# A change to a kernel

A Trainium2 kernel in raw Bass. Each change is traced through the code before it is run; then its result is given, and at the end why.

## The inputs

From the reference program:

~~~python
D_MODEL = 1024
BATCH = 1
SEQ = 512
DEPTH = 1
N_META = 16
D_CONV_GRP = D_MODEL
CONV_WIDTH = 3
CONV_HEADS = 8
SSD_HEADS = 16
SSD_HEAD_DIM = 64
D_SSD = SSD_HEADS * SSD_HEAD_DIM
SSD_GROUPS = 4
D_STATE = 128
SSD_CONV = 4
CHUNK = 128
D_MIX = D_CONV_GRP + D_SSD
SSD_XBC = D_SSD + 2 * SSD_GROUPS * D_STATE
D_IN_PROJ = 3 * D_CONV_GRP + D_SSD + SSD_XBC + SSD_HEADS
N_EXPERTS = 32
TOP_K = 4
D_FF = D_MODEL
SWIGLU_ALPHA = 1.702
SWIGLU_LIMIT = 7.0
MOE_BLOCK = 128
EPS = 1e-5
kernel_name = "hymba_conv_ssd_moe_layer"
_drawn_inputs = setup_inputs
def setup_inputs(seed: int = 0) -> dict:
    key = jax.random.key(seed)
    ks = jax.random.split(key, 24)
    f32 = jnp.float32
    nrm = lambda k, shp, s: jax.random.normal(k, shp, f32) * s
    dt = jnp.exp(jax.random.uniform(ks[9], (DEPTH, SSD_HEADS), f32)
                 * (jnp.log(0.1) - jnp.log(0.001)) + jnp.log(0.001))
    return {
        "x": nrm(ks[0], (BATCH, SEQ, D_MODEL), 1.0),
        "meta_tokens": nrm(ks[1], (N_META, D_MODEL), 1.0),
        "norm_mix_w": 1.0 + nrm(ks[2], (DEPTH, D_MODEL), 0.02),
        "w_in": nrm(ks[3], (DEPTH, D_MODEL, D_IN_PROJ), D_MODEL ** -0.5),
        "conv_short_w": nrm(ks[4], (DEPTH, CONV_WIDTH, D_CONV_GRP), CONV_WIDTH ** -0.5),
        "conv_norm_w": 1.0 + nrm(ks[5], (DEPTH, D_CONV_GRP), 0.02),
        "ssd_conv_w": nrm(ks[6], (DEPTH, SSD_CONV, SSD_XBC), SSD_CONV ** -0.5),
        "ssd_conv_b": nrm(ks[7], (DEPTH, SSD_XBC), 0.01),
        "ssd_dt_bias": dt + jnp.log(-jnp.expm1(-dt)),
        "ssd_a_log": jnp.log(jax.random.uniform(ks[8], (DEPTH, SSD_HEADS), f32, 1.0, 16.0)),
        "ssd_d": 1.0 + nrm(ks[10], (DEPTH, SSD_HEADS), 0.1),
        "ssd_norm_w": 1.0 + nrm(ks[11], (DEPTH, D_SSD), 0.02),
        "w_out": nrm(ks[12], (DEPTH, D_MIX, D_MODEL), D_MIX ** -0.5),
        "norm_ffn_w": 1.0 + nrm(ks[13], (DEPTH, D_MODEL), 0.02),
        "router_w": nrm(ks[14], (DEPTH, D_MODEL, N_EXPERTS), D_MODEL ** -0.5),
        "router_b": nrm(ks[15], (DEPTH, N_EXPERTS), 0.01),
        "w_gate_up": nrm(ks[16], (DEPTH, N_EXPERTS, D_MODEL, 2 * D_FF), D_MODEL ** -0.5),
        "b_gate_up": nrm(ks[17], (DEPTH, N_EXPERTS, 2 * D_FF), 0.01),
        "w_down": nrm(ks[18], (DEPTH, N_EXPERTS, D_FF, D_MODEL), D_FF ** -0.5),
        "b_down": nrm(ks[19], (DEPTH, N_EXPERTS, D_MODEL), 0.01),
        "norm_final_w": 1.0 + nrm(ks[20], (D_MODEL,), 0.02),
    }
def setup_inputs(seed=0):
    import zlib
    import numpy as np
    out = dict(_drawn_inputs(seed))
    spreads = {}
    factors = {'b_gate_up': 8.0, 'b_down': 8.0, 'norm_final_w': 2.946}
    for name, (base, spread) in spreads.items():
        noise = np.random.default_rng([zlib.crc32(name.encode()), seed]).standard_normal(out[name].shape)
        drawn = base * np.exp(spread * noise) if base else spread * noise
        out[name] = __import__('jax').numpy.asarray(drawn.astype(out[name].dtype))
    for name, factor in factors.items():
        out[name] = (out[name] * factor).astype(out[name].dtype)
    return out
~~~

## The kernel

This version passes the check below. Parts that the changes do not touch are left out, as marked.

~~~python
from contextlib import ExitStack
import numpy as np
import concourse.bass as bass
from concourse import mybir
F32 = mybir.dt.float32
F32R = mybir.dt.float32r
BF16 = mybir.dt.bfloat16
I32 = mybir.dt.int32
U32 = mybir.dt.uint32
ALU = mybir.AluOpType
ACT = mybir.ActivationFunctionType
AX_X = mybir.AxisListType.X
ds = bass.ds
P = 128
D = 1024
KC = D // P
META = 16
SEQ = 512
LEN = META + SEQ
TT = SEQ // P
# ... lines 21 to 24 left out
EXPERTS, TOPK = 32, 4
EPS = 1e-5
ALPHA, LIMIT = 1.702, 7.0
BLOCK = 96
# ... lines 29 to 35 stand in the diff
LANES, LANE = 4, 32
GRANULES = BLOCK // LANE
QUARTER = D // LANES
FF_HALF = 512
FF_LANE = FF_HALF // LANES
# ... lines 41 to 51 left out
class Steps:
    def __init__(self, eng, sem):
        self.eng, self.sem, self.before, self.n = eng, sem, 0, 0
    def done(self, ins):
        ins.then_inc(self.sem, 1)
        self.n += 1
    def settled(self):
        self.eng.wait_ge(self.sem, self.before + self.n)
    def enter(self, i, per):
        self.start, self.per = self.before + self.n, per
        self.before, self.n = i * per + self.start, 0
    def leave(self, times):
        assert self.n == self.per, (self.n, self.per)
        self.before, self.n = self.start + self.per * times, 0
def build(nc, xT_d, xrow_d, par_d, wdt_d, win_d, wout_d, rows_d, rw_d, rb_d, moe_d, bgu_d, bd_d, out_d):
    ctx = ExitStack()
    with ctx:
        def sem(name):
            return ctx.enter_context(nc.semaphore(name))
        def sb(name, shape, dt=F32):
            return ctx.enter_context(nc.sbuf_tensor(name, shape, dt))
        acs_d = nc.dram_tensor("acs_scratch", [TT, HEADS, P], F32).ap()
# ... lines 74 to 80 stand in the diff
        with nc.sbuf_tensor("reg_vcs", [P, (2 + 2 * KC) * SEQ], F32) as reg_vcs:
            pass
        moe_f = sb("moe_f", [P, (2 + 2 * KC) * SEQ])
# ... lines 84 to 89 left out
        reg_x = sb("reg_x", [P, 2 * D])
        reg_b = sb("reg_b", [P, 2 * D])
        reg_tq = sb("reg_tq", [P, 2 * 532 + 2 * LEN])
        reg_t, reg_q = reg_tq[:, 0:2 * 532], reg_tq[:, 2 * 532:]
        def slot(s):
            return ring[:, s * PIECE:(s + 1) * PIECE] if s < SLOTS else ring2[:, (s - SLOTS) * PIECE:(s - SLOTS + 1) * PIECE]
        def view(region, at, *shape):
            n = int(np.prod(shape))
            v = region[:, at:at + n]
            if len(shape) == 2:
                v = v.rearrange("p (a b) -> p a b", a=shape[0])
            if len(shape) == 3:
                v = v.rearrange("p (a b c) -> p a b c", a=shape[0], b=shape[1])
            return v
# ... lines 104 to 109 left out
        xdt = view(reg_x, 0, HEADS, HD)
        xw = view(reg_x, D, HEADS, HD)
        b_tok = view(reg_b, 0, GROUPS, P)
        cb_m = view(reg_b, 512, GROUPS, P)
        state = view(reg_b, D, HEADS, HD)
# ... lines 115 to 122 left out
        score = view(ring, 4 * PIECE, HEADS, P)
        acs_b = view(ring, 5 * PIECE, HEADS, P)
        pk, t1, t2, t3 = (view(reg_cs, LEN * (KC + n), LEN) for n in range(4))
        pad_tile = view(reg_cs, LEN * (KC + 4), EXPERTS * CAPACITY * 2 // P).bitcast(I32)
        h2 = view(late_a, 0, TT, D)
        w_ffn, w_fin = view(reg_k, 0, D), view(reg_k, D, D)
        x_res = view(reg_x, 0, 2, D)
        n2b = view(reg_b, 0, 2, D)
        n2T = view(reg_v, 0, KC, P)
        junk = view(late_a, 5824, D)
        onehot = view(late_a, 4096, TT * TOPK, EXPERTS)
        posb = view(late_a, 4608, TT, EXPERTS)
        picked = view(late_a, 4736, TOPK, EXPERTS)
        logit = view(late_a, 4864, EXPERTS)
        flag = view(late_a, 4928, EXPERTS, BLOCKS_MAX - 1)
        cum = view(late_a, 5120, EXPERTS * (BLOCKS_MAX - 1))
# ... lines 139 to 145 stand in the diff
        xT = view(moe_f, 1792, KC, BLOCK)
# ... lines 147 to 153 stand in the diff
        dtk = sb("dtk", [P, (TT + 1) * 80])
        dec = sb("dec", [P, HEADS])
# ... lines 156 to 170 left out
        top_i = sb("top_i", [P, 8], U32)
        top_f = sb("top_f", [P, 8])
        gates = sb("gates", [P, TT * TOPK])
        small = sb("small", [P, 8])
        cnt = sb("cnt", [P, EXPERTS])
        pos_f = sb("pos_f", [P, TT * TOPK])
        pos_i = sb("pos_i", [P, TT * TOPK], U32)
        val = sb("val", [P, TT * TOPK * 2], I32)
        more_f = sb("more_f", [P, 4])
        more_i = sb("more_i", [P, 4], I32)
        blocks = sb("blocks", [P, 2 * LIST + 6], I32)
# ... lines 182 to 188 stand in the diff
        w_in = [sem(f"w_in{s}") for s in range(PIECES)]
        consts = sem("consts")
# ... lines 191 to 208 left out
        x_res_in, out_done, h2_ready, h2_ss, n2_ready, n2_out = (
            [sem("x_res_in0"), sem("x_res_in1")], sem("out_done"), sem("h2_ready"), sem("h2_ss"), sem("n2_ready"),
# ... lines 211 to 216 left out
        idx_in, idx_moved, x_in, xT_ready, lane_ready = (
            sem("idx_in"), sem("idx_moved"), sem("x_in"), sem("xT_ready"), sem("lane_ready"))
        bias_in, up_raw, bias_ready = sem("bias_in"), sem("up_raw"), sem("bias_ready")
# ... lines 220 to 231 stand in the diff
        A_TILES, A_ITER = 4, XBC_TILES // 4
        B_TILES, B_USES = 6, 8
# ... lines 234 to 237 left out
        FREE_C = 1 + XBC_TILES // 2 + 4 * TT
        FREE0 = 1 + XBC_TILES // 2
# ... lines 240 to 245 stand in the diff
        def pair(k, hf, n):
            return bank[:, 2 * (k % 2) + hf, 0:n]
# ... lines 248 to 251 left out
        def _(sp):
# ... lines 253 to 261 left out
            def hold(sem, value):
                sp.wait_ge(sem, value)
                sp.sem_inc(sp_passed, 1)
            with sp.Fori(1, A_ITER) as i:
                for s in range(2):
                    hold(wl_ready, i * A_TILES - 1 + s)
                    sp.dma_start(slot(s)[:, 0:KC * 256], win_d[ds(2 * i + s, 1)]).then_inc(w_in[s], 16)
            def second(i, waits):
                for s in range(3):
                    if waits:
                        hold(wl_ready, WT_B + (i * B_TILES - B_TILES) + 4 + s)
# ... lines 273 to 293 left out
            def wout(r, s):
                sp.dma_start(slot(s)[:, 0:2 * D], wout_d[r]).then_inc(w_in[s], 16)
# ... lines 296 to 306 left out
                wout(r, WOUT_SLOT[r])
            sp.wait_ge(tile_done, TD_C + KC)
# ... lines 309 to 314 stand in the diff
                    sp.dma_start(x_res[:, m % 2, :], xrow_d[(m + 2) * P:(m + 3) * P, :]).then_inc(x_res_in[m % 2], 16)
                if m == 2:
                    for n in range(8):
                        sp.wait_ge(wout_used, 4 + n + 1)
                        if n < 2:
                            wout(n, n)
                        else:
# ... lines 322 to 327 stand in the diff
            sp.dma_start(blocks[0:1, 2 * EXPERTS:2 * LIST],
                         list_d.rearrange("(o q) t -> o (q t)", o=1)).then_inc(list_in, 16)
            def pieces(j, e):
                for q in range(PIECES):
                    hold(piece_used, j * PIECES + (q + 1 - PIECES))
# ... lines 333 to 336 left out
            n_blocks = sp.value_load(blocks[0:1, 2 * LIST + 4:2 * LIST + 5], min_val=EXPERTS, max_val=LIST - 1)
            with sp.If(n_blocks > EXPERTS):
# ... lines 339 to 357 stand in the diff
            sp.wait_ge(out_out, 16 * TT)
        @block.gpsimd
        def _(pool):
            steps = Steps(pool, pool_steps)
            g = nc.gpsimd
            steps.done(g.memset(ones[:, :], 1.0))
            steps.done(g.memset(ident[:, :], 0.0))
# ... lines 365 to 371 stand in the diff
                            pattern=[[-1, P]], channel_multiplier=1).then_inc(consts, 1)
            g.affine_select(out=mask[:, :], in_=mask[:, :], compare_op=ALU.is_ge, fill=0.0, base=0,
                            pattern=[[1, P]], channel_multiplier=-1).then_inc(consts, 1)
            g.affine_select(out=lt_bf[:, :], in_=ones_bf[:, :], compare_op=ALU.is_gt, fill=0.0, base=0,
                            pattern=[[1, P]], channel_multiplier=-1).then_inc(consts, 1)
            for t, pattern, base in ((iota_e, [[1, EXPERTS]], 0), (iota_cap, [[CAPACITY, EXPERTS]], 0),
                                     (blk_base, [[CAPACITY, EXPERTS], [BLOCK, BLOCKS_MAX - 1]], BLOCK),
                                     (blk_expert, [[1, EXPERTS], [0, BLOCKS_MAX - 1]], 0)):
                g.iota(t[:, :], pattern=pattern, base=base, channel_multiplier=0,
                       allow_small_or_imprecise_dtypes=True).then_inc(consts, 1)
            g.iota(qcol[:, :], pattern=[[1, 1]], base=1, channel_multiplier=1,
# ... lines 383 to 389 stand in the diff
            pool.dma_start(table_d.rearrange("(p r) t -> p (r t)", p=P), pad_tile).then_inc(table_filled, 16)
            def hold(*waits):
                for sem, value in waits:
                    pool.wait_ge(sem, value)
                pool.sem_inc(pool_passed, 1)
            pool.wait_ge(xbc_ready, XBC_TILES)
            g.tensor_copy(chunk, xbc[:, :, META:META + P]).then_inc(chunk_ready, 1)
            with pool.Fori(1, TT) as i:
# ... lines 398 to 409 stand in the diff
                                         in_=val[:, 2 * c:2 * c + 2], in_offset=None).then_inc(table_out, 16)
            steps.settled()
            pool.wait_ge(table_out, 16 * TT * TOPK)
# ... lines 413 to 425 stand in the diff
                                         in_offset=bass.IndirectOffsetOnAxis(
                                             ap=idx_next[:, 2 * n:2 * n + 1].bitcast(U32), axis=0),
# ... lines 428 to 462 stand in the diff
            a = nc.scalar
            for c in range(KC):
# ... lines 465 to 471 left out
            for c in range(KC):
                act.wait_ge(norm_ready, c + 1)
                a.copy(n_hi[:, c, :], nT[:, c, :]).then_inc(nh_ready, 1)
            def split(n, done, s, t, here=None):
# ... lines 476 to 479 left out
                a.copy(w_hi[:, n % 2, :], slot(s)[:, t * KC * P:(t + 1) * KC * P]).then_inc(wh_ready, 1)
# ... lines 481 to 486 left out
            steps.settled()
# ... lines 488 to 510 left out
            a.copy(b_tok[0:META, :, :].rearrange("p g n -> p (g n)"), bank[0:META, 6, :]).then_inc(meta_b, 1)
            with act.Fori(0, TT) as i:
# ... lines 513 to 527 left out
                a.copy(b_tok.rearrange("p g n -> p (g n)"), bank[:, 6, :]).then_inc(b_ready, 1)
# ... lines 529 to 571 left out
            def root(m):
                act.wait_ge(h2_ready, m + 1)
                a.activation(junk, h2[:, m, :], ACT.Square, accum_out=small[:, m:m + 1]).then_inc(h2_ss, 1)
                act.wait_ge(rs_raw, GROUPS + 1 + m)
                a.activation(small[:, m:m + 1], small[:, m:m + 1], ACT.Sqrt).then_inc(rs_root, 1)
            def route(m):
                act.wait_ge(n2T_done, m + 1)
                act.wait_ge(logit_done, m)
                a.copy(n2T.rearrange("p c t -> p (c t)"),
                       bank[:, 2 * m:2 * m + 2, :].rearrange("p a b -> p (a b)")).then_inc(n2T_ready, 1)
                act.wait_ge(top_ready, m + 1)
                a.activation(gates[:, m * TOPK:(m + 1) * TOPK], top[:, 0:TOPK], ACT.Exp, bias=small[:, 4:5],
# ... lines 584 to 591 left out
            route(3)
            act.wait_ge(gmT_done, 1)
# ... lines 594 to 609 stand in the diff
                a.activation(junk, o_sb[m], ACT.Square, accum_out=small[:, m:m + 1]).then_inc(h2_ss, 1)
                act.wait_ge(o_ms, m + 1)
                a.activation(small[:, m:m + 1], small[:, m:m + 1], ACT.Sqrt).then_inc(rs_root, 1)
        @block.vector
        def _(dve):
# ... lines 615 to 617 left out
            def rooted(base=None):
                roots[0] += 1
                dve.wait_ge(rs_root, roots[0] if base is None else base)
# ... lines 621 to 623 left out
            for hf in range(2):
                v.tensor_scalar(t1[:, hf * HALF:(hf + 1) * HALF], pair(hf, 0, HALF), 1.0 / D, EPS, ALU.mult, ALU.add
                                ).then_inc(free[hf], 1)
            rooted()
            steps.done(v.reciprocal(t1, t1))
            steps.settled()
            dve.wait_ge(par_in, 32)
            for c in range(KC):
                v.scalar_tensor_tensor(nT[:, c, :], nT[:, c, :], col("norm_mix", c), t1, ALU.mult, ALU.mult
# ... lines 633 to 652 left out
            dve.wait_ge(consts, 1)
# ... lines 654 to 657 left out
            dve.wait_ge(consts, 2)
            for c in range(TT + 1):
                lo, hi = (0, META) if c == 0 else (META + (c - 1) * P, META + c * P)
                v.tensor_tensor_scan(t2[0:HEADS, lo:hi], ones[0:HEADS, 0:hi - lo], t1[0:HEADS, lo:hi], 0.0,
                                     ALU.mult, ALU.add).then_inc(acs_ready, 1)
            dve.wait_ge(wend_e, 5)
            v.tensor_tensor(pk[32:32 + HEADS, :], t3[0:HEADS, :], pk[0:HEADS, :], ALU.mult).then_inc(pk_ready, 1)
            v.tensor_copy(pk[64:64 + HEADS, :], t2[0:HEADS, :]).then_inc(pk_ready, 1)
            with dve.Fori(0, A_ITER) as i:
                steps.enter(i, 3 * A_TILES)
                for t in range(A_TILES):
# ... lines 669 to 671 left out
                    steps.done(v.tensor_scalar(conv_acc[:, 0:LEN], stage[:, 0:LEN], tap(0),
                                               par[:, ds(i * A_TILES + t + PAR["ssd_bias"], 1)], ALU.mult, ALU.add))
                    for k in range(1, 4):
                        steps.settled()
                        ins = v.scalar_tensor_tensor(conv_acc[:, 0:LEN], stage[:, k:k + LEN], tap(k),
                                                     conv_acc[:, 0:LEN], ALU.mult, ALU.add)
# ... lines 678 to 687 left out
            v.tensor_tensor(xw[0:META, :, :], bank[0:META, 4:6, :].rearrange("p a (h d) -> p (a h) d", d=HD),
                            dtk[0:META, 32:48].unsqueeze(2).to_broadcast([META, HEADS, HD]), ALU.mult).then_inc(meta_x, 1)
            dve.wait_ge(meta_done, 1)
# ... lines 691 to 697 stand in the diff
                steps.enter(i, 12)
                def freed(n):
# ... lines 700 to 706 left out
                def head_norms(i, gated=None):
# ... lines 708 to 712 left out
                    steps.settled()
                    for t in range(2):
                        yc = y_turns[:, ds(i * 2 + t, 1), :].rearrange("p o l -> p (o l)")
                        v.scalar_tensor_tensor(yc, yc, par[:, ds(i * 2 + (t + PAR["conv_norm"] - 2), 1)],
                                               sqb[:, t, 0:SEQ], ALU.mult, ALU.mult).then_inc(yc_ready, 1)
# ... lines 718 to 723 left out
                steps.done(v.tensor_tensor(cb_m, bank[:, 7, :].rearrange("p (g l) -> p g l", g=GROUPS),
                                           mask[:, :].unsqueeze(1).to_broadcast([P, GROUPS, P]), ALU.mult))
# ... lines 726 to 758 left out
                def gate_conv(k, t):
                    dve.wait_ge(tile_done, used(k))
                    steps.settled()
                    v.tensor_tensor(y_conv[:, ds(i * 2 + t, 1), :].rearrange("p o l -> p (o l)"), v_sb[:, t, :],
                                    pair(k, 0, SEQ), ALU.mult).then_inc(free[k % 2], 1)
# ... lines 764 to 776 left out
                v.tensor_tensor(state.rearrange("p h d -> p (h d)"), state.rearrange("p h d -> p (h d)"),
                                bank[:, 6:8, :].rearrange("p a b -> p (a b)"), ALU.add).then_inc(state_ready, 1)
# ... lines 779 to 789 left out
            def group_norm(g):
# ... lines 791 to 797 left out
                for t in range(2):
                    v.scalar_tensor_tensor(y_ssd[:, 2 * g + t, :], y_ssd[:, 2 * g + t, :], col("ssd_norm", 2 * g + t),
                                           sq[:, 0, 0:SEQ], ALU.mult, ALU.mult).then_inc(ys_ready, 1)
            dve.wait_ge(y_free, TT)
            for k in range(KC):
# ... lines 803 to 807 left out
                v.tensor_tensor(y_ssd[:, k, :], y_ssd[:, k, :], z_sb[:, k % 2, :], ALU.mult).then_inc(yz_ready, 1)
# ... lines 809 to 813 left out
            def residual(m):
                dve.wait_ge(out_done, m + 1)
                dve.wait_ge(x_res_in[m % 2], 16 * (m // 2 + 1))
                v.tensor_tensor(h2[:, m, :], x_res[:, m % 2, :], bank[:, 2 * m:2 * m + 2, :].rearrange("p a b -> p (a b)"),
                                ALU.add).then_inc(h2_ready, 1)
                dve.wait_ge(h2_ss, m + 1)
                v.tensor_scalar(small[:, m:m + 1], small[:, m:m + 1], 1.0 / D, EPS, ALU.mult, ALU.add).then_inc(rs_raw, 1)
                rooted()
                steps.done(v.reciprocal(small[:, m:m + 1], small[:, m:m + 1]))
                steps.settled()
# ... lines 824 to 827 left out
                v.scalar_tensor_tensor(n2b[:, m % 2, :], h2[:, m, :], small[:, m:m + 1], w_ffn, ALU.mult, ALU.mult
                                       ).then_inc(n2_ready, 1)
            def choose(m):
                dve.wait_ge(logit_done, m + 1)
                dve.wait_ge(router_in, 32)
                steps.done(v.tensor_tensor(logit, bank[:, 2 * m, 0:EXPERTS], rb[:, :], ALU.add))
                steps.settled()
                steps.done(v.max(top[:, :], logit))
                steps.settled()
                v.tensor_scalar(small[:, 4:5], top[:, 0:1], -1.0, None, ALU.mult).then_inc(top_ready, 1)
                steps.done(v.max_index(top_i[:, :], top[:, :], logit))
                steps.settled()
                steps.done(v.tensor_copy(top_f[:, :], top_i[:, :]))
                steps.settled()
                for k in range(TOPK):
                    ins = v.tensor_scalar(onehot[:, m * TOPK + k, :], iota_e[:, :], top_f[:, k:k + 1], None, ALU.is_equal)
                steps.done(ins)
                steps.settled()
                steps.done(v.tensor_reduce(logit, onehot[:, m * TOPK:(m + 1) * TOPK, :].rearrange("p k e -> p e k"),
                                           AX_X, ALU.add))
                steps.settled()
                v.tensor_copy(m_bf[:, m * EXPERTS:(m + 1) * EXPERTS], logit).then_inc(m_ready, 1)
                dve.wait_ge(gate_e, m + 1)
                steps.done(v.reciprocal(small[:, 6:7], small[:, 5:6]))
# ... lines 852 to 857 stand in the diff
                steps.settled()
                steps.done(v.tensor_tensor(picked, onehot[:, m * TOPK:(m + 1) * TOPK, :],
                                           posb[:, m, :].unsqueeze(1).to_broadcast([P, TOPK, EXPERTS]), ALU.mult))
                steps.settled()
                pm = pos_f[:, m * TOPK:(m + 1) * TOPK]
                steps.done(v.tensor_reduce(pm, picked, AX_X, ALU.add))
                steps.settled()
                v.tensor_copy(pos_i[:, m * TOPK:(m + 1) * TOPK], pm).then_inc(pos_ready, 1)
# ... lines 866 to 878 left out
            steps.settled()
# ... lines 880 to 882 left out
            steps.settled()
            flags = flag.rearrange("p e b -> p (e b)")
            steps.done(v.memset(hit, 1.0))
            steps.settled()
# ... lines 887 to 908 left out
            dve.sem_inc(gm_ready, 1)
            def x_transposed(n):
                dve.wait_ge(x_in, n * (16 * GRANULES))
                v.transpose(xT.rearrange("p b (g r) -> p g b r", g=GRANULES),
                            xg.rearrange("p g (b r) -> p g b r", r=LANE)).then_inc(xT_ready, 1)
            dve.sem_inc(gu_free, 2)
            dve.wait_ge(bias_in, 16)
            up_bias = bias.rearrange("p (n k b) -> p n k b", k=2, b=FF_BLOCKS)[:, :, 1, :]
            v.tensor_scalar(up_bias, up_bias, 1.0, None, ALU.add).then_inc(bias_ready, 1)
# ... lines 918 to 920 left out
            n_blocks = dve.value_load(blocks[0:1, 2 * LIST + 4:2 * LIST + 5], min_val=EXPERTS, max_val=LIST - 1)
            with dve.Fori(0, n_blocks) as j:
                e = dve.value_load(blocks[0:1, ds(2 * j + 1, 1)], min_val=0, max_val=EXPERTS - 1)
                def swiglu(h):
                    gu = bank[:, 2 * h:2 * h + 2, :].rearrange("p a b -> p (a b)")[:, 0:GRANULES * 2 * FF_LANE]
# ... lines 926 to 928 left out
                    dve.wait_ge(piece_used, j * PIECES + (4 * h + 4))
                    v.transpose(glu.rearrange("p b (g r) -> p g b r", g=GRANULES), gate).then_inc(gate_raw, 1)
                    dve.wait_ge(gate_raw, j * 2 + h + 1)
                    for b in range(FF_BLOCKS):
                        ins = v.tensor_scalar(glu[:, b, :], glu[:, b, :], bias_col(0, b), LIMIT, ALU.add, ALU.min)
                    ins.then_inc(glu_ready, 1)
                    v.transpose(up.rearrange("p b (g r) -> p g b r", g=GRANULES), lin).then_inc(gu_free, 1)
                    dve.wait_ge(gu_free, j * 2 + h + 3)
                    for b in range(FF_BLOCKS):
                        ins = v.tensor_scalar(up[:, b, :], up[:, b, :], bias_col(1, b), 1.0 - LIMIT, ALU.add, ALU.max)
# ... lines 939 to 941 left out
                    v.scalar_tensor_tensor(up, up, 1.0 + LIMIT, glu, ALU.min, ALU.mult).then_inc(lin_ready, 1)
                    dve.wait_ge(lin_ready, j * 2 + h + 1)
                    dve.wait_ge(sig_ready, j * 2 + h + 1)
                    v.tensor_tensor(act_h[h], up, sig, ALU.mult).then_inc(act_ready, 1)
# ... lines 946 to 971 stand in the diff
                v.tensor_scalar(small[:, m:m + 1], small[:, m:m + 1], 1.0 / D, EPS, ALU.mult, ALU.add).then_inc(o_ms, 1)
                if m + 1 < TT:
# ... lines 974 to 976 left out
                steps.settled()
                v.scalar_tensor_tensor(o_sb[m], o_sb[m], small[:, m:m + 1], w_fin, ALU.mult, ALU.mult
                                       ).then_inc(o_ready, 1)
        @block.tensor
        def _(pe):
            mm = nc.tensor.matmul
            def wtile(s, c, t):
                return slot(s)[:, (t * KC + c) * P:(t * KC + c + 1) * P]
            def mm3(out, n, c, first, width):
                for m, (w, x) in enumerate(((w_hi, n_hi), (w_hi, n_lo), (w_lo, n_hi))):
                    ins = mm(out, w[:, n % 2, c * P:(c + 1) * P], x[:, c, first:first + width],
                             start=c == 0 and m == 0, stop=c == KC - 1 and m == 2)
                return ins
            pe.wait_ge(consts, 2)
            for c in range(KC):
                pe.wait_ge(sq_ready, c + 1)
                for hf in range(2):
                    ins = mm(pair(hf, 0, HALF), ones[:, :], sqb[:, c % 2, hf * HALF:(hf + 1) * HALF],
# ... lines 995 to 997 left out
            for c in range(KC):
                pe.wait_ge(norm_ready, c + 1)
                for hf in range(2):
# ... lines 1001 to 1031 left out
            with pe.Fori(0, TT) as i:
# ... lines 1033 to 1070 left out
                for t in range(2):
                    pe.wait_ge(sq_ready, i * 2 + (KC + 1 + t))
                    pe.wait_ge(free[t], i * 4 + FREE0 + 3)
                    mm(pair(t, 0, SEQ), ones[:, :], sqb[:, t, 0:SEQ], start=True, stop=True).then_inc(tile_done, 1)
# ... lines 1075 to 1121 left out
            def logits(m):
                pe.wait_ge(n2T_ready, m + 1)
                pe.wait_ge(router_in, 32)
                for c in range(KC):
                    ins = mm(bank[:, 2 * m, 0:EXPERTS], n2T[:, c, :], rw[:, c * EXPERTS:(c + 1) * EXPERTS],
                             start=c == 0, stop=c == KC - 1)
                ins.then_inc(logit_done, 1)
            def rank(m):
                pe.wait_ge(m_ready, m + 1)
                for n in range(m + 1):
                    ins = mm(bank[:, 2 * m + 1, 0:EXPERTS], (lt_bf if n == m else ones_bf)[:, :],
                             m_bf[:, n * EXPERTS:(n + 1) * EXPERTS], start=n == 0, stop=n == m)
                if m == TT - 1:
                    for n in range(TT):
# ... lines 1136 to 1142 stand in the diff
                for r in range(4, 8):
                    ins = out_proj(r, m, WOUT_SLOT[r], False, r == 7)
# ... lines 1145 to 1168 left out
            pe.sem_inc(out_done, 1)
# ... lines 1170 to 1172 left out
            pe.wait_ge(gm_ready, 1)
            for m in range(TT):
                ins = nc.tensor.transpose(bank[0:EXPERTS, 5, m * P:(m + 1) * P], gm[:, m, :], ident[:, :])
            ins.then_inc(gmT_done, 1)
            pe.wait_ge(list_in, 16)
            n_blocks = pe.value_load(blocks[0:1, 2 * LIST + 4:2 * LIST + 5], min_val=EXPERTS, max_val=LIST - 1)
            with pe.Fori(0, n_blocks) as j:
                def lanes(b, x, at, w, first, last):
                    out = bank[:, b:b + 2, :].rearrange("p a b -> p (a b)")
                    for g in range(GRANULES):
                        for l in range(LANES):
                            ins = mm(out[l * LANE:(l + 1) * LANE, g * QUARTER:(g + 1) * QUARTER],
                                     x[:, at, g * LANE:(g + 1) * LANE], w[:, l * QUARTER:(l + 1) * QUARTER],
                                     start=first and g != 1, stop=last, skip_group_check=True)
                    return ins
                def piece(q):
                    pe.wait_ge(w_in[q], j * 16 + 16 * (HELD[q] + 1))
                    for u in range(2):
                        w = slot(q)[:, u * D:(u + 1) * D]
# ... lines 1192 to 1197 left out
                    ins.then_inc(piece_used, 1)
                pe.wait_ge(xT_ready, j + 1)
                pe.wait_ge(gu_free, j * 2 + 1)
                for q in range(4):
                    piece(q)
# ... lines 1203 to 1209 stand in the diff
                pe.wait_ge(act_ready, j * 2 + 2)
                piece(10)
                piece(11)
# ... lines 1213 to 1222 stand in the diff
    import concourse.bacc as bacc
    from concourse.bass_utils import run_bass_kernel_spmd
# ... lines 1225 to 1231 left out
    x = a["x"].reshape(SEQ, D)
    tokens = np.concatenate([a["meta_tokens"], x], axis=0)
# ... lines 1234 to 1244 left out
    c_b, c_c, c_x, z, xbc = 0, D, 2 * D, 3 * D, 4 * D
# ... lines 1246 to 1249 left out
    win = np.stack([tiled(np.concatenate([w_in[:, m:m + P], w_in[:, n:n + P]], axis=1)) for m, n in pairs])
    wdt = chunks(w_in[:, 6 * D:6 * D + HEADS]).reshape(P, -1)
    wout = a["w_out"][0].reshape(8, 2, P, D).transpose(0, 2, 1, 3).reshape(8, P, 2 * D)
    rows = np.broadcast_to(np.concatenate([a["norm_ffn_w"][0], a["norm_final_w"]]), (P, 2 * D))
# ... lines 1254 to 1272 left out
~~~

## The check

Each version is built for the chip and then run in the instruction-level simulator with its race detector on. The run must end, and the outputs must be finite and agree with the reference within bounds. A version can fail by a data race, a semaphore race, a deadlock, NaN or inf, wrong values, a read of memory that it has not written, or a refusal by the build. The simulator fills memory that was never written with NaN and refuses most reads of bytes that still belong to an earlier tile. The race detector takes semaphore waits and drains, with what follows from them, as order. Queue order serves between TensorE's matmuls and transposes, except in the row-tile case below; on another engine it does not order a compute instruction's write after an earlier compute instruction's read, whatever the distance. It also counts as data races, when nothing orders them, two engines on one PSUM bank and 32-partition quadrant, reads included; two matmuls from different row tiles of one tiling mode into one bank and quadrant; and two Pool instructions in which different Q7 cores both read or both write the same 16 partitions, the cores being counted from each operand's start partition. A wait on an engine's compute instruction covers its earlier compute instructions. Most reads of SBUF or PSUM bytes last written under another tensor's name are refused, padding included.

## Change 1, to the kernel above

~~~diff
--- before.py
+++ after.py
@@ -29,7 +29,7 @@
 BLOCKS_MAX = -(-SEQ // BLOCK)
 CAPACITY = BLOCKS_MAX * BLOCK
 LIST = 2 * EXPERTS
-PAD = 4096
+SPARE = EXPERTS * CAPACITY // P
 GU, DN = 8, 4
 PIECE = KC * 256
 PIECES = GU + DN
@@ -74,7 +74,7 @@
         n2_d = nc.dram_tensor("n2_scratch", [SEQ, D], F32).ap()
         table_d = nc.dram_tensor("slot_table", [EXPERTS * CAPACITY, 2], I32).ap()
         list_d = nc.dram_tensor("block_list", [EXPERTS, 2], I32).ap()
-        yk_d = nc.dram_tensor("expert_rows", [TOPK * SEQ, D], F32).ap()
+        acc_d = nc.dram_tensor("expert_sum", [SEQ + SPARE, D], F32).ap()
         ring = sb("ring", [P, SLOTS * PIECE])
         late_a = sb("reg_a", [P, XBC_TILES * LEN])
         reg_a = late_a
@@ -139,7 +139,7 @@
         hit = view(late_a, 5312, EXPERTS * (BLOCKS_MAX - 1))
         hit2 = view(late_a, 5504, EXPERTS * (BLOCKS_MAX - 1))
         gm = view(late_a, 5696, TT, EXPERTS)
-        b_down = view(reg_x, 0, D)
+        b_down = view(moe_f, 6656, D)
         gT = view(late_a, 6848, TT, P)
         xg = view(moe_f, 5120, GRANULES, QUARTER)
         y_sb = view(moe_f, 1024, GRANULES, QUARTER)
@@ -147,7 +147,7 @@
         glu, up, sig = (view(moe_f, 2560 + n * FF_BLOCKS * BLOCK, FF_BLOCKS, BLOCK) for n in range(3))
         bias = view(moe_f, 6144, EXPERTS * 4 * FF_BLOCKS)
         act_h = [view(moe_f, 3712 + n * FF_BLOCKS * BLOCK, FF_BLOCKS, BLOCK) for n in range(2)]
-        yk = view(ring, 0, 3 * TOPK, D)
+        acc = view(ring, 0, TT, D)
         o_sb = [view(r, n * D, D) for r in (reg_b, reg_x) for n in range(2)]
         par = sb("par", [P, PAR_W])
         wdt = sb("wdt", [P, KC * HEADS])
@@ -182,7 +182,7 @@
         idx_raw = sb("idx_raw", [P, GRANULES * 2], I32)
         idx_next = sb("idx_next", [P, GRANULES * 2], I32)
         idx_now = sb("idx_now", [P, GRANULES * 2], I32)
-        lane_off = sb("lane_off", [P, GRANULES * 2], I32)
+        lane_off = sb("lane_off", [P, GRANULES], I32)
         bank = ctx.enter_context(nc.psum_tensor("bank", [P, 8, 512], F32))
         xT_in = [sem(f"xT_in{n}") for n in range(4)]
         par_in, rows_in, router_in = sem("par_in"), sem("rows_in"), sem("router_in")
@@ -220,12 +220,12 @@
         piece_used, gu_free, glu_ready, sig_ready, act_ready = (
             sem("piece_used"), sem("gu_free"), sem("glu_ready"), sem("sig_ready"), sem("act_ready"))
         gate_raw, up_ready, lin_ready = sem("gate_raw"), sem("up_ready"), sem("lin_ready")
-        y_ready, y_free_moe, y_out, y_room = sem("y_ready"), sem("y_free_moe"), sem("y_out"), sem("y_room")
-        bd_in, gm_ready, gmT_done, gmT_ready, bias_done, bias_added = (
-            sem("bd_in"), sem("gm_ready"), sem("gmT_done"), sem("gmT_ready"), sem("bias_done"), sem("bias_added"))
-        yk_in, o_sum, o_ms, o_ready, out_out = (
-            [sem(f"yk_in{n}") for n in range(3)], sem("o_sum"), sem("o_ms"), sem("o_ready"), sem("out_out"))
-        yk_half = [sem("yk_half_first"), sem("yk_half_last")]
+        y_ready, y_out, y_room = sem("y_ready"), sem("y_out"), sem("y_room")
+        bd_in, gm_ready, gmT_done, gmT_ready, bias_done = (
+            sem("bd_in"), sem("gm_ready"), sem("gmT_done"), sem("gmT_ready"), sem("bias_done"))
+        acc_in, o_sum, o_ms, o_ready, out_out = (
+            [sem(f"acc_in{n}") for n in range(TT)], sem("o_sum"), sem("o_ms"), sem("o_ready"), sem("out_out"))
+        h2_out, gate_kept = sem("h2_out"), sem("gate_kept")
         sp_passed, pool_passed = sem("sp_passed"), sem("pool_passed")
         dve_steps, act_steps, pool_steps = sem("dve_steps"), sem("act_steps"), sem("pool_steps")
         free = [free_a, free_b]
@@ -240,6 +240,7 @@
         WOUT_SLOT = [4, 5, 0, 1, 2, 3, 4, 5]
         WOUT_USE = [1, 1, 10, 10, 6, 2, 2, 2]
         LAST_TILE = [2, 3, 4, 5, 6, 7, 0, 1]
+        BIAS_BANK = [0, 2, 6, 4]
         HELD = [11, 11, 6, 2, 2, 2] + [0] * (PIECES - SLOTS)
         Z_AT = [(0, 0), (1, 0), (0, 1), (1, 1), (2, 0), (2, 1), (3, 0), (3, 1)]
         Z_USE = [9, 9, 5, 1]
@@ -309,6 +310,8 @@
             for q in range(SLOTS, PIECES):
                 sp.dma_start(slot(q), moe_d[0, q]).then_inc(w_in[q], 16)
             for m in range(TT):
+                sp.wait_ge(h2_ready, m + 1)
+                sp.dma_start(acc_d[m * P:(m + 1) * P, :], h2[:, m, :]).then_inc(h2_out, 16)
                 sp.wait_ge(n2_ready, m + 1)
                 sp.dma_start(n2_d[m * P:(m + 1) * P, :], n2b[:, m % 2, :]).then_inc(n2_out[m % 2], 16)
                 if m + 2 < TT:
@@ -322,6 +325,7 @@
                             q = n % SLOTS
                             sp.dma_start(slot(q), moe_d[0, q]).then_inc(w_in[q], 16)
             sp.dma_start(bias, bgu_d).then_inc(bias_in, 16)
+            sp.dma_start(b_down[0:EXPERTS, :], bd_d).then_inc(bd_in, 16)
             sp.wait_ge(list_ready, 1)
             sp.dma_start(list_d, more_i[0:EXPERTS, 0:2]).then_inc(list_out, 16)
             sp.wait_ge(list_out, 16)
@@ -339,19 +343,9 @@
                 with sp.Fori(EXPERTS, n_blocks) as j:
                     e = sp.value_load(blocks[0:1, ds(2 * j + 1, 1)], min_val=0, max_val=EXPERTS - 1)
                     pieces(j, e)
-            hold(piece_used, n_blocks * PIECES)
-            sp.dma_start(b_down[0:EXPERTS, :], bd_d).then_inc(bd_in, 16)
             hold(y_out, n_blocks * (16 * GRANULES))
             for m in range(TT):
-                if m >= 3:
-                    sp.wait_ge(o_sum, m - 2)
-                rows = yk_d.rearrange("(k t) d -> t k d", k=TOPK)[m * P:(m + 1) * P]
-                if 0 < m < TT - 1:
-                    sp.dma_start(yk[:, m % 3 * TOPK:(m % 3 + 1) * TOPK, :], rows).then_inc(yk_in[m % 3], 16)
-                else:
-                    for hf in range(2):
-                        sp.dma_start(yk[:, 2 * hf:2 * hf + 2, :], rows[:, 2 * hf:2 * hf + 2, :]
-                                     ).then_inc(yk_in[0] if hf == 0 else yk_half[m // (TT - 1)], 16)
+                sp.dma_start(acc[:, m, :], acc_d[m * P:(m + 1) * P, :]).then_inc(acc_in[m], 16)
             for m in range(TT):
                 sp.wait_ge(o_ready, m + 1)
                 sp.dma_start(out_d[m * P:(m + 1) * P, :], o_sb[m]).then_inc(out_out, 16)
@@ -365,7 +359,10 @@
             steps.done(g.memset(mask[:, :], 1.0))
             steps.done(g.memset(ones_bf[:, :], 1.0))
             steps.done(g.memset(pk[:, :], 0.0))
-            steps.done(g.memset(pad_tile, PAD * LANES))
+            steps.done(g.memset(pad_tile, 0))
+            steps.settled()
+            pads = pad_tile.rearrange("p (n t) -> p n t", t=2)
+            steps.done(g.iota(pads[:, :, 0], pattern=[[LANES, SPARE]], base=SEQ * LANES, channel_multiplier=0))
             steps.done(g.memset(blocks[:, :], 0))
             steps.settled()
             g.affine_select(out=ident[:, :], in_=ident[:, :], compare_op=ALU.not_equal, fill=1.0, base=0,
@@ -383,7 +380,6 @@
                    allow_small_or_imprecise_dtypes=True).then_inc(consts, 1)
             v3 = val[:, :].rearrange("p (m k t) -> p m k t", m=TT, k=TOPK)
             g.iota(v3[:, :, :, 0], pattern=[[P * LANES, TT], [0, TOPK]], base=0, channel_multiplier=LANES).then_inc(consts, 1)
-            g.iota(v3[:, :, :, 1], pattern=[[P * LANES, TT], [SEQ * LANES, TOPK]], base=0, channel_multiplier=LANES).then_inc(consts, 1)
             b2 = blocks[:, 0:2 * EXPERTS].rearrange("p (e t) -> p e t", t=2)
             g.iota(b2[:, :, 0], pattern=[[CAPACITY, EXPERTS]], base=0, channel_multiplier=0).then_inc(consts, 1)
             g.iota(b2[:, :, 1], pattern=[[1, EXPERTS]], base=0, channel_multiplier=0).then_inc(consts, 1)
@@ -398,12 +394,13 @@
                 hold((state_ready, i + 1))
                 g.tensor_copy(chunk, xbc[:, :, ds(i * P + META, P)]).then_inc(chunk_ready, 1)
             pool.wait_ge(table_filled, 16)
-            pool.wait_ge(consts, 12)
+            pool.wait_ge(consts, 11)
             for m in range(TT):
                 if m == TT - 1:
                     pool.wait_ge(out_done, TT)
                     steps.done(g.memset(xg, 0.0))
                 pool.wait_ge(pos_ready, m + 1)
+                pool.wait_ge(gate_kept, m + 1)
                 for k in range(TOPK):
                     c = m * TOPK + k
                     g.indirect_dma_start(out=table_d, out_offset=bass.IndirectOffsetOnAxis(ap=pos_i[:, c:c + 1], axis=0),
@@ -413,13 +410,18 @@
             for s in n2_out:
                 pool.wait_ge(s, 16 * TT // 2)
             n2_parts = n2_d.rearrange("t (l x) -> (t l) x", l=LANES)
-            yk_parts = yk_d.rearrange("t (l x) -> (t l) x", l=LANES)
+            acc_parts = acc_d.rearrange("t (l x) -> (t l) x", l=LANES)
+            raw, nxt, now = (x[:, :].rearrange("p (g t) -> p g t", t=2) for x in (idx_raw, idx_next, idx_now))
             def list_rows(base):
                 for l in range(LANES):
                     pool.dma_start(idx_raw[l * LANE:(l + 1) * LANE, :],
                                    table_d[ds(base, BLOCK), :].rearrange("(r g) t -> r (g t)", g=GRANULES)).then_inc(idx_in, 16)
             def lane_rows():
-                return g.tensor_tensor(idx_next[:, :], idx_raw[:, :], lane_off[:, :], ALU.add)
+                g.tensor_tensor(nxt[:, :, 0], raw[:, :, 0], lane_off[:, :], ALU.add).then_inc(idx_moved, 1)
+                g.tensor_copy(nxt[:, :, 1].bitcast(F32), raw[:, :, 1].bitcast(F32)).then_inc(idx_moved, 1)
+            def keep_rows():
+                g.tensor_copy(now[:, :, 0], nxt[:, :, 0]).then_inc(idx_moved, 1)
+                g.tensor_copy(now[:, :, 1].bitcast(F32), nxt[:, :, 1].bitcast(F32)).then_inc(idx_moved, 1)
             def gather():
                 for n in range(GRANULES):
                     g.indirect_dma_start(out=xg[:, n, :], out_offset=None, in_=n2_parts,
@@ -428,35 +430,37 @@
                                          bounds_check=SEQ * LANES - 1, oob_is_err=False).then_inc(x_in, 16)
             def scatter():
                 for n in range(GRANULES):
-                    g.indirect_dma_start(out=yk_parts, in_=y_sb[:, n, :], in_offset=None,
+                    g.indirect_dma_start(out=acc_parts, in_=y_sb[:, n, :], in_offset=None,
                                          out_offset=bass.IndirectOffsetOnAxis(
-                                             ap=idx_now[:, 2 * n + 1:2 * n + 2].bitcast(U32), axis=0),
-                                         bounds_check=TOPK * SEQ * LANES - 1, oob_is_err=False).then_inc(y_out, 16)
+                                             ap=idx_now[:, 2 * n:2 * n + 1].bitcast(U32), axis=0),
+                                         bounds_check=(SEQ + SPARE) * LANES - 1, oob_is_err=True, compute_op=ALU.add
+                                         ).then_inc(y_out, 16)
             list_rows(0)
             pool.wait_ge(lane_ready, LANES)
             pool.wait_ge(idx_in, 16 * LANES)
-            lane_rows().then_inc(idx_moved, 1)
-            pool.wait_ge(idx_moved, 1)
+            lane_rows()
+            pool.wait_ge(idx_moved, 2)
             gather()
             pool.wait_ge(list_in, 16)
             n_blocks = pool.value_load(blocks[0:1, 2 * LIST + 4:2 * LIST + 5], min_val=EXPERTS, max_val=LIST - 1)
             pool.wait_ge(x_in, 16 * GRANULES)
-            g.tensor_copy(idx_now[:, :], idx_next[:, :]).then_inc(idx_moved, 1)
-            pool.wait_ge(idx_moved, 2)
+            keep_rows()
+            pool.wait_ge(idx_moved, 4)
+            pool.wait_ge(h2_out, 16 * TT)
             pool.sem_inc(y_room, 1)
             with pool.Fori(0, n_blocks) as j:
                 base = pool.value_load(blocks[0:1, ds(2 * j + 2, 1)], min_val=0, max_val=EXPERTS * CAPACITY - BLOCK)
                 list_rows(base)
                 hold((idx_in, j * (16 * LANES) + 32 * LANES))
-                lane_rows().then_inc(idx_moved, 1)
-                hold((idx_moved, j * 2 + 3), (xT_ready, j + 1))
+                lane_rows()
+                hold((idx_moved, j * 4 + 6), (xT_ready, j + 1))
                 gather()
-                hold((y_ready, j + 1))
+                hold((y_ready, j + 2))
                 scatter()
                 hold((y_out, j * (16 * GRANULES) + 16 * GRANULES), (x_in, j * (16 * GRANULES) + 32 * GRANULES))
+                keep_rows()
+                hold((idx_moved, j * 4 + 8))
                 pool.sem_inc(y_room, 1)
-                g.tensor_copy(idx_now[:, :], idx_next[:, :]).then_inc(idx_moved, 1)
-                hold((idx_moved, j * 2 + 4))
         @block.scalar
         def _(act):
             steps = Steps(act, act_steps)
@@ -594,16 +598,18 @@
             a.copy(gT[0:EXPERTS].rearrange("p m t -> p (m t)"), bank[0:EXPERTS, 5, :]).then_inc(gmT_ready, 1)
             act.wait_ge(list_in, 16)
             n_blocks = act.value_load(blocks[0:1, 2 * LIST + 4:2 * LIST + 5], min_val=EXPERTS, max_val=LIST - 1)
-            act.sem_inc(y_free_moe, 1)
+            act.sem_inc(y_ready, 1)
             with act.Fori(0, n_blocks) as j:
                 for h in range(2):
                     act.wait_ge(glu_ready, j * 2 + h + 1)
                     a.activation(sig, glu, ACT.Sigmoid, scale=ALPHA).then_inc(sig_ready, 1)
                 act.wait_ge(piece_used, j * PIECES + PIECES)
                 act.wait_ge(y_room, j + 1)
-                a.copy(y_sb.rearrange("p g x -> p (g x)"), bank[:, 4:6, :].rearrange("p a b -> p (a b)")[:, 0:GRANULES * QUARTER]
-                       ).then_inc(y_ready, 1)
-                act.sem_inc(y_free_moe, 1)
+                y = bank[:, 4:6, :].rearrange("p a b -> p (a b)")
+                for n in range(GRANULES):
+                    ins = a.activation(y_sb[:, n, :], y[:, n * QUARTER:(n + 1) * QUARTER], ACT.Copy,
+                                       scale=idx_now[:, 2 * n + 1:2 * n + 2].bitcast(F32))
+                ins.then_inc(y_ready, 1)
             a.activation(small[:, 7:8], ones[:, 0:1], ACT.Sqrt).then_inc(rs_root, 1)
             for m in range(TT):
                 act.wait_ge(o_sum, m + 1)
@@ -691,7 +697,7 @@
             v.tensor_copy(state.rearrange("p h d -> p (h d)"),
                           bank[:, 4:6, :].rearrange("p a b -> p (a b)")).then_inc(state_ready, 1)
             dve.wait_ge(table_filled, 16)
-            dve.wait_ge(consts, 12)
+            dve.wait_ge(consts, 11)
             for l in range(LANES):
                 v.memset(lane_off[l * LANE:(l + 1) * LANE, :], l).then_inc(lane_ready, 1)
             with dve.Fori(0, TT) as i:
@@ -852,6 +858,9 @@
                 steps.settled()
                 gm = gates[:, m * TOPK:(m + 1) * TOPK]
                 steps.done(v.tensor_scalar(gm, gm, small[:, 6:7], None, ALU.mult))
+                steps.settled()
+                v3 = val[:, :].rearrange("p (m k t) -> p m k t", m=TT, k=TOPK)
+                v.tensor_copy(v3[:, m, :, 1].bitcast(F32), gm).then_inc(gate_kept, 1)
             def place(m):
                 dve.wait_ge(rank_done, m + 1)
                 steps.done(v.tensor_tensor(posb[:, m, :], bank[:, 2 * m + 1, 0:EXPERTS], iota_cap[:, :], ALU.add))
@@ -946,26 +955,13 @@
                 swiglu(0)
                 swiglu(1)
                 x_transposed(j + 2)
-            for m in range(TT):
-                dve.wait_ge(bias_done, m + 1)
-                b = 2 * (m % 2)
-                v.tensor_tensor(h2[:, m, :], h2[:, m, :], bank[:, b:b + 2, :].rearrange("p a b -> p (a b)"), ALU.add
-                                ).then_inc(bias_added, 1)
-            dve.wait_ge(bias_added, TT)
             roots[0] += 1
             def combine(m):
-                dve.wait_ge(yk_in[m % 3], 16 * (m // 3 + 1))
-                acc = h2[:, m, :]
-                for k in range(TOPK):
-                    if m in (0, TT - 1) and k == 2:
-                        dve.wait_ge(yk_half[m // (TT - 1)], 16)
-                    ins = v.scalar_tensor_tensor(o_sb[m], yk[:, m % 3 * TOPK + k, :],
-                                                 gates[:, m * TOPK + k:m * TOPK + k + 1], acc, ALU.mult, ALU.add)
-                    acc = o_sb[m]
-                    if k < TOPK - 1:
-                        steps.done(ins)
-                        steps.settled()
-                ins.then_inc(o_sum, 1)
+                dve.wait_ge(bias_done, m + 1)
+                dve.wait_ge(acc_in[m], 16)
+                b = BIAS_BANK[m]
+                v.tensor_tensor(o_sb[m], acc[:, m, :], bank[:, b:b + 2, :].rearrange("p a b -> p (a b)"), ALU.add
+                                ).then_inc(o_sum, 1)
             combine(0)
             for m in range(TT):
                 dve.wait_ge(h2_ss, TT + m + 1)
@@ -1136,7 +1132,7 @@
                         ins = mm(bank[:, 2 * m + 1, EXPERTS:2 * EXPERTS], ones_bf[:, :],
                                  m_bf[:, n * EXPERTS:(n + 1) * EXPERTS], start=n == 0, stop=n == m)
                 ins.then_inc(rank_done, 1)
-            pe.wait_ge(consts, 12)
+            pe.wait_ge(consts, 11)
             for m in range(3):
                 if m == 2:
                     n2_transposes(0)
@@ -1203,7 +1199,7 @@
                 pe.wait_ge(gu_free, j * 2 + 2)
                 for q in range(4, GU):
                     piece(q)
-                pe.wait_ge(y_free_moe, j + 1)
+                pe.wait_ge(y_ready, j + 1)
                 pe.wait_ge(act_ready, j * 2 + 1)
                 piece(8)
                 piece(9)
@@ -1213,10 +1209,10 @@
             pe.wait_ge(gmT_ready, 1)
             pe.wait_ge(bd_in, 16)
             for m in range(TT):
-                if m >= 2:
-                    pe.wait_ge(bias_added, m - 1)
+                if m == TT - 1:
+                    pe.wait_ge(y_ready, n_blocks + 1)
                 for hf in range(2):
-                    ins = mm(bank[:, 2 * (m % 2) + hf, :], gT[0:EXPERTS, m, :], b_down[0:EXPERTS, hf * 512:(hf + 1) * 512],
+                    ins = mm(bank[:, BIAS_BANK[m] + hf, :], gT[0:EXPERTS, m, :], b_down[0:EXPERTS, hf * 512:(hf + 1) * 512],
                              start=True, stop=True)
                 ins.then_inc(bias_done, 1)
 def kernel(**inputs):
~~~

### Trace

1. Hunks in order.
- `PAD` becomes `SPARE = EXPERTS*CAPACITY//P`. `BLOCKS_MAX` = ceil(512/96) = 6, `CAPACITY` = 576, `SPARE` = 18432/128 = 144.
- `yk_d` becomes `acc_d`, [656, 1024].
- `b_down` moves to `moe_f` 6656. `acc` replaces `yk` in `ring`. `lane_off` becomes [P, 3].
- Semaphores: `y_free_moe`, `bias_added`, `yk_*` go; `acc_in`, `h2_out`, `gate_kept` come. `BIAS_BANK` is new.
- SP: h2 stores, earlier `b_down` load, one hold removed, `acc` loads.
- Pool: pad iota, one consts iota removed, 12 becomes 11, `gate_kept` wait, index moves, accumulating scatter, new counts.
- ACT: scaled Copy per granule, `y_ready` seeded with 1.
- DVE: gates into `val`, short `combine`. PE: `y_ready` waits, bias banks.

2. Does `consts` reach 11? The increments are three `affine_select`, four loop iotas, `qcol`, `v3[..., 0]`, and two for `b2`: 3+4+1+1+2 = 11. The printed waits for 12 all became 11.

3. Pads: `memset(pad_tile, 0)`, `steps.settled()`, then the iota writes 2048+4n for n = 0..143 on every partition. A second `settled()` precedes the DMA to `table_d`. Partition p fills table rows 144p..144p+143, so row r holds spare n = r mod 144. The 96 rows of a block are consecutive and therefore name 96 distinct spares. Tokens within one expert are distinct too. The Trainium skill's DMA page wants indices unique within one scatter, and they are. The largest index is 2048+572+3 = 2623, equal to `(SEQ + SPARE) * LANES - 1`.

4. `b_down`: `bias` occupies 6144..6655 with `FF_BLOCKS` = 512/128 = 4, that is 32·16 = 512 words. `b_down` is 6656..7679 of 9216; `xg` ends at 5888. Can its DMA hit live out-projection input in the aliased region? SP has passed `n2_ready` 4, which follows `residual(3)` and `out_done` 4. It is written and read through `moe_f`. PE waits `bd_in` 16. Ordered.

5. `acc` covers ring words 0..4095, slots 0 and 1. The removed `hold(piece_used, n_blocks * PIECES)` protected them. `hold(y_out, n_blocks * 48)` needs the last scatter, which needs the last ACT result, issued after `piece_used` = j*12+12. The order survives transitively.

6. h2 stores: SP waits `h2_ready` m+1, before the existing `n2_ready` m+1, so no new cycle appears. Pool waits the full `h2_out` 64 before raising `y_room`. With the bias addition gone, no printed line rewrites h2 afterwards.

7. Gates: DVE settles the multiplication, copies four gates into `v3[:, m, :, 1]`, and increments `gate_kept`. Pool waits m+1 before its DMAs of `val`. DVE has passed `consts` 11 by then, so the iota of column 0 is behind it. The bytes are disjoint anyway.

8. `idx_moved` by hand: first lane move 2, first keep 4. Trip 0: lane 6, keep 8, matching j*4+6 and j*4+8. Trip 1: 10, 12. The last trip ends at 4·n_blocks+4. Each move increments twice and every wait wants both. `idx_raw` is reloaded only after the lane moves; `idx_next` is rewritten only after `x_in` covers the gather.

9. Can ACT read stale gates from `idx_now`? `y_room` j+1 now follows the hold on the keep copies. Can Pool overwrite them under ACT? Pool has waited `y_ready` j+2, ACT's last granule for block j, plus `y_out` for the scatters. Both directions close.

10. `y_ready`: the ACT sequencer gives 1, then one per block. PE trip 0 wants 1. The activation that gives 2 depends on PE's pieces, so it cannot meet that wait. Pool trip 0 wants 2. PE at the end wants n_blocks+1 for banks 4 and 5, exactly the final value.

11. ACT operands: PSUM banks 4 and 5, columns n*256; n = 2 starts bank 5. The scale is a [P, 1] fp32 view in SBUF, a form the ScalarE page allows. Partition 32l+r, granule n matches table row 3r+n, so gate and row agree.

12. Bias banks: m=0 uses 0,1 and m=1 uses 2,3. PE's `act_ready` j*2+2 wait puts DVE's last gate/up reads behind. Banks 6,7 were last read before the block list was built. `combine` takes one PSUM and one SBUF input and waits `bias_done` and `acc_in[m]`. `o_sb` over `n2b` is safe because Pool waited `n2_out` long before `y_out`.

13. Accumulating scatter: `compute_op=ALU.add` from Pool is the SWDGE path, which may accumulate. Three scatters fly together, on distinct rows by step 3. Blocks are separated by `y_out`. No two accumulates touch the same bytes unordered.

14. What does an accumulate read? The DMA page says it reads its destination and writes it later. Rows 0..511 of `acc_d` come from the h2 stores `acc_d[m * P:(m + 1) * P, :]`, m = 0..3. Who writes rows 512..655? The declaration writes nothing, and no line of the diff stores there before the scatter. Unseen lines cannot name the new `acc_d`, since they are unchanged.

15. Are these rows reached? Four picks for 512 tokens give 2048 entries. At least 32 blocks of 96 rows give 3072, so at least 1024 rows are pads. With `oob_is_err=True` and the bound 2623 they are in range and not skipped. Pad input in `xg` is zero or older finite data and the gate is 0, so y is 0. The sum is then unwritten NaN plus 0, written back as NaN. Previously pads lay at 16384, beyond the bound of 8191, and were dropped.

16. Does the NaN reach an output? SP loads only rows 0..511 and gather reads `n2_d`, so values of the final result stay sound. The fault is the read of never-written DRAM itself.

17. Weighing: counts, banks, aliases and ordering all close. The remaining fault is met on every schedule, at the first block with a pad. It should be reported as a read of unwritten memory; the same event could be reported as NaN on the way. If the simulator does not inspect an accumulate's destination, the version would pass, because the poisoned rows are never consumed. The forecast is a failure on the unwritten spare rows, with that reservation.

Verdict before the run: it reads memory that it has not written, or goes out of bounds (chance of passing: 42 in 100).

### Result

The version passed the check. It also gave the right result on a Trainium2 chip.

## Why change 1 passed

A near version failed with a data race:

~~~text
RaceCondition: Single-core race (core 0)
WRITE(reg_x) without proper synchronization with prior op READ(reg_x) which is PE instruction #11630, but this WRITE is only synchronized with PE instructions through #11629.
Prior Instruction I-3838 :  PE Matmult wait:S[y_ready]>=R[PE_tmp_3835] out=[dt.float32@bank_set+2048:[[4096, 128], [1, 512]]] in=[dt.float32@reg_x_set:[[2048, 32], [1, 512]], dt.float32@reg_a_set+7232:[[8448, 32], [1, 128]]] start_tensor_calc=True stop_tensor_calc=True tile_size=(32, 128) tile_position=(0, 0) 
[cut]
~~~

From that version to this one:

~~~diff
--- before.py
+++ after.py
@@ -140,5 +140,5 @@
         hit2 = view(late_a, 5504, EXPERTS * (BLOCKS_MAX - 1))
         gm = view(late_a, 5696, TT, EXPERTS)
-        b_down = view(reg_x, 0, D)
+        b_down = view(moe_f, 6656, D)
         gT = view(late_a, 6848, TT, P)
         xg = view(moe_f, 5120, GRANULES, QUARTER)
@@ -326,4 +326,5 @@
                             sp.dma_start(slot(q), moe_d[0, q]).then_inc(w_in[q], 16)
             sp.dma_start(bias, bgu_d).then_inc(bias_in, 16)
+            sp.dma_start(b_down[0:EXPERTS, :], bd_d).then_inc(bd_in, 16)
             sp.wait_ge(list_ready, 1)
             sp.dma_start(list_d, more_i[0:EXPERTS, 0:2]).then_inc(list_out, 16)
@@ -343,6 +344,4 @@
                     e = sp.value_load(blocks[0:1, ds(2 * j + 1, 1)], min_val=0, max_val=EXPERTS - 1)
                     pieces(j, e)
-            hold(piece_used, n_blocks * PIECES)
-            sp.dma_start(b_down[0:EXPERTS, :], bd_d).then_inc(bd_in, 16)
             hold(y_out, n_blocks * (16 * GRANULES))
             for m in range(TT):
~~~

The easiest place to break is the overlap of the bias matmuls and `combine`. The passing kernel first ran four additions, each behind `dve.wait_ge(bias_done, m + 1)`, then `dve.wait_ge(bias_added, TT)`. So every PE read of `b_down` was over before any `o_sb` write. The change removes both, and the only wait on PE in `combine(m)` is for `bias_done` m+1.

`o_sb` takes two slices of `reg_b`, then two of `reg_x`, so `o_sb[2]` is `reg_x` 0..1023. With the near version's `b_down = view(reg_x, 0, D)`, `combine(2)` may write those bytes after `bias_done` 3 while PE still reads them for m = 3. The message fits. The prior read waits on `y_ready`, as only m = 3 does, and writes at 2048 = 4·512, bank `BIAS_BANK[3]`. DVE is covered through #11629, but the read is #11630. The message does not print the writer; `combine(2)` is likely.

`b_down = view(moe_f, 6656, D)` keeps it right: words 6656..7679 lie past `bias` (6144..6655), and no other printed view of `moe_f` overlaps them. The rule comes from the message and the check: a wait covers PE only up to the instruction that incremented.

The accumulate into unwritten `acc_d` rows was accepted. SP loads rows 0..511 only, all stored from `h2` and ordered by `h2_out`.

The trace in hindsight. Steps 16 and 17 went wrong, step 16 in its last sentence. They assumed that an accumulating DMA into never-written rows is refused; the run shows that it was not. The counts and addresses of steps 14 and 15 hold: at least 1024 pad entries reach rows 512..655, which no printed line initialises. Step 16 already had the decisive fact: `acc_d[m * P:(m + 1) * P, :]` reads only rows 0..511, and the gather reads `n2_d`. No NaN from the spare rows can reach an output. How the checker treats an accumulate's destination was not stated beforehand, so certainty on that point was unavailable.

The real risk was not visited. Step 4 checked only the place of `b_down` and the order of its load. Step 12 called `o_sb` safe over `n2b` without listing what else had shared `reg_x`, or what the four removed additions, each behind `dve.wait_ge(bias_done, m + 1)`, had ordered. The line `for r in (reg_b, reg_x) for n in range(2)` beside the removed `view(reg_x, 0, D)` shows why the buffer was moved.

To carry over. When a change removes a pass whose waits stood between matmul reads and later writes, list every buffer those matmuls read and compare its bytes with each later output view. For scratch rows that only absorb padding, trace whether any load consumes them before forecasting a failure.
